# A change to a kernel

A Trainium2 kernel in raw Bass. Each change is traced through the code before it is run; then its result is given, and at the end why.

## The inputs

From the reference program:

~~~python
D_MODEL = 1024
BATCH = 1
SEQ = 128
DEPTH = 1
DEC_BATCH = 1
DEC_SEQ = 256
PAST_LEN = 128
GRID_W = 64
EPS = 1e-6
N_MOD = 6
A_HEADS = 8
A_HEAD_DIM = 64
A_V_DIM = 2 * A_HEAD_DIM
A_QK_W = A_HEADS * 2 * A_HEAD_DIM
A_V_W = A_HEADS * A_V_DIM
Q_BLOCK = 128
ROPE_BASE = 10000.0
S_INNER = 2 * D_MODEL
S_HEADDIM = 64
S_HEADS = S_INNER // S_HEADDIM
S_GROUPS = 4
S_HPG = S_HEADS // S_GROUPS
S_STATE = 128
S_CONV = 3
S_CHUNK = 128
S_CONV_CH = S_INNER + 2 * S_GROUPS * S_STATE
N_EXPERTS = 16
EC_FACTOR = 2
D_FF = 2 * D_MODEL
IN_SIZES = (A_QK_W, A_QK_W, A_V_W, S_INNER, S_CONV_CH, 2 * S_HEADS, 2 * D_MODEL)
IN_SPLIT = tuple(sum(IN_SIZES[:i + 1]) for i in range(len(IN_SIZES) - 1))
IN_WIDTH = sum(IN_SIZES)
kernel_name = 'hybrid_diffattn_ssd_ec_diffusion_step'
~~~

The reference program's inputs, by name, type and shape:

~~~text
x_prompt: float32 [1, 128, 1024]
x_sample: float32 [1, 256, 1024]
cache_k: float32 [1, 1, 128, 8, 128]
cache_v: float32 [1, 1, 128, 8, 128]
state_ssd: float32 [1, 1, 2, 32, 64, 128]
c: float32 [1, 1024]
c_ctx: float32 [1024]
w_ada: float32 [1, 1024, 6144]
b_ada: float32 [1, 6144]
g_pre_mix: float32 [1, 1024]
g_post_mix: float32 [1, 1024]
g_pre_ffn: float32 [1, 1024]
g_post_ffn: float32 [1, 1024]
w_in: float32 [1, 1024, 10304]
lam_q1: float32 [1, 64]
lam_k1: float32 [1, 64]
lam_q2: float32 [1, 64]
lam_k2: float32 [1, 64]
w_subln: float32 [1, 128]
conv_w: float32 [1, 3, 3072]
conv_b: float32 [1, 3072]
dt_bias: float32 [1, 2, 32]
a_log: float32 [1, 2, 32]
d_skip: float32 [1, 32]
w_ssd_norm: float32 [1, 2048]
w_o_attn: float32 [1, 1024, 1024]
w_o_ssd: float32 [1, 2048, 1024]
w_out: float32 [1, 1024, 1024]
w_router: float32 [1, 1024, 16]
w_gate: float32 [1, 16, 1024, 2048]
w_up: float32 [1, 16, 1024, 2048]
w_down: float32 [1, 16, 2048, 1024]
~~~

## The kernel

This version passes the check below. Parts that the changes do not touch are left out, as marked.

~~~python
import math
from contextlib import ExitStack
import numpy as np
import concourse.bass as bass
from concourse import mybir
F32 = mybir.dt.float32
U32 = mybir.dt.uint32
ALU = mybir.AluOpType
ACT = mybir.ActivationFunctionType
AX = mybir.AxisListType
P = 128
NT = 3
NTOK = NT * P
D = 1024
KT = D // P
EPS = 1e-6
CW = 512
A_HEADS, A_HD, A_VD = 8, 64, 128
# ... lines 19 to 55 left out
MIXER_CHUNKS = mixer_chunks()
# ... lines 57 to 123 left out
class Count:
    def __init__(self, eng, sem):
        self.eng, self.sem, self.n = eng, sem, 0
    def do(self, ins):
        self.n += 1
        return ins.then_inc(self.sem, 1)
    def settle(self):
        self.eng.wait_ge(self.sem, self.n)
def build(nc, t_in, t_out, consts, scratch):
    ctx = ExitStack()
    with ctx:
        arena = ctx.enter_context(nc.sbuf_tensor("arena", [P, 53184], F32))
        psum = ctx.enter_context(nc.psum_tensor("psum", [P, 8, 512], F32))
        sems = {}
        def sem(name):
            if name not in sems:
                sems[name] = ctx.enter_context(nc.semaphore(name))
            return sems[name]
        def at(kib, *shape):
            n = int(np.prod(shape))
            off = int(kib * 256)
            assert off + n <= 53184, (kib, shape)
            v = arena[:, off:off + n]
            if len(shape) == 1:
                return v
            names = "abcd"[:len(shape)]
            return v.rearrange(f"p ({' '.join(names)}) -> p {' '.join(names)}",
                               **{k: s for k, s in zip(names[1:], shape[1:])})
# ... lines 152 to 181 left out
        mergedT = at(122, KT, NTOK)
# ... lines 183 to 218 left out
        vT = at(162, 4, D)
# ... lines 220 to 232 left out
        x = at(110, NT, D)
# ... lines 234 to 247 left out
        y = at(134, NT, D)
# ... lines 249 to 252 left out
        idx_s, idx_p = at(154, NE * CAP_S), at(99, NE * CAP_P)
        x2T = at(146, KT, NTOK)
        xe0 = at(162, KT, GE, HALF)
        stage_s, stage_p = at(146, D), at(150, D)
        sq_out = at(166, D)
        ysq_out = at(162, 2, CW)
        h_sb = at(156, 2, 2 * P)
# ... lines 260 to 265 stand in the diff
        diag = at(203.75, 2, 4, P)
        yg = at(178, NT, D)
        mod_rows = at(89.25, 2, CW)
        weight_slot = {0: slots[0], 1: slots[1], 2: slots[2], 3: slots[3], "a": slots[4], "b": at(134, KT, CW),
                       "c": early_7, "d": at(153, KT, CW), "e": at(170, KT, CW)}
        last_sq = at(32, 2, NT, CW)
        mixer_w, expert_w, dt_cols = t_in["mixer_chunks"], t_in["expert_chunks"], t_in["dt_columns"]
        NM = len(MIXER_CHUNKS)
        chunk_no = {c[0]: n for n, c in enumerate(MIXER_CHUNKS)}
        chunk_slot = [c[4] for c in MIXER_CHUNKS]
        slot_load = [chunk_slot[:n].count(s_) for n, s_ in enumerate(chunk_slot)]
        last_in_slot = [max([m for m in range(n) if chunk_slot[m] == s_], default=None) for n, s_ in enumerate(chunk_slot)]
        AT = {}
# ... lines 279 to 294 left out
        TILES = (1, 2, 0)
        pieces = [("index", "s"), ("index", "p"), ("turn", 0), ("turn", 1), ("turn", 2)]
# ... lines 297 to 301 left out
        def y_sq(t, half):
            n = {0: 44, 1: 28, 2: 30}[t] + half
            return stat[:, n:n + 1]
# ... lines 305 to 322 left out
        def _(pe):
            n_p, n_x, n_f, n_t = [0], [0], [0], [0]
            x_ring = [4, 4, 0]
            AT["chunk_end"] = {}
            def p_written():
                pe.wait_ge(sem("p_free"), n_p[0])
            def x_written():
                pe.wait_ge(sem("x_free"), n_x[0])
            def p_bank(k=1):
                n = n_p[0]
                n_p[0] += k
                if n + k > 4:
                    pe.wait_ge(sem("p_free"), n + k - 4)
                return psum[:, n % 4] if k == 1 else None
            def p_done(mm):
                mm.then_inc(sem("p_ready"), 1)
            def x_bank():
                n = n_x[0]
                n_x[0] += 1
                first, size, since = x_ring
                if n - since >= size:
                    pe.wait_ge(sem("x_free"), n - size + 1)
                return psum[:, first + (n - since) % size]
            def x_ring_is(first, size):
                x_written()
                x_ring[:] = first, size, n_x[0]
            def x_done(mm):
                mm.then_inc(sem("x_ready"), 1)
            def chunk(*key):
                n = chunk_no[key]
                slot = chunk_slot[n]
                pe.wait_ge(sem(f"w_in_slot{slot}"), 16 * (slot_load[n] + 1))
                return weight_slot[slot]
            def chunk_used(key, signal="p_ready", value=None):
                AT["chunk_end"][chunk_no[key]] = (signal, n_p[0] if value is None else value)
            def cm_tile(key, ct):
                w = chunk(*key)
                b = p_bank()
# ... lines 361 to 363 left out
                p_done(mm)
                if ct == 3:
                    chunk_used(key)
            def tm_tile(key, t):
                w = chunk(*key)
                b = p_bank()
# ... lines 370 to 372 left out
                p_done(mm)
                if t == 2:
                    chunk_used(key)
            def ada(n, b):
                w = chunk("ada", n)
# ... lines 378 to 382 left out
            def ada_cm(j):
                pe.wait_ge(sem(ada_at[j][0]), ada_at[j][1])
                b = x_bank()
# ... lines 386 to 388 left out
                x_done(mm)
                AT["ada_x"].append(n_x[0])
            def first_ada(n):
                p_done(ada(n, p_bank()))
                chunk_used(("ada", n))
                ada_at.append(("p_free", n_p[0]))
            ada_at = []
            AT["ada_x"] = []
            def transposes(blocks):
                b = x_bank()
                at_ = 0
                for src in blocks:
                    rows, width = src.shape[0], int(np.prod(src.shape[1:]))
                    mm = pe.transpose(b[0:width, at_:at_ + rows], src, ident[0:rows, 0:rows])
# ... lines 403 to 426 left out
                    pe.wait_ge(sem("p_free"), first_n + ct - 3)
# ... lines 428 to 464 left out
            pe.wait_ge(sem("p_free"), dt_at)
# ... lines 466 to 530 left out
                        pe.wait_ge(sem("x_free"), btm_at)
# ... lines 532 to 557 left out
                        pe.wait_ge(sem("x_free"), hT1_at)
# ... lines 559 to 575 left out
            pe.wait_ge(sem("x_free"), cm_at[5])
# ... lines 577 to 583 left out
            pe.wait_ge(sem("x_free"), cm_at[10])
            for ct in range(4):
                pe.wait_ge(sem("p_free"), gs + ct + 1)
# ... lines 587 to 589 left out
            pe.wait_ge(sem("vector_sum"), 3)
            for ct in range(4):
                pe.wait_ge(sem("p_free"), gs + 4 + ct + 1)
# ... lines 593 to 596 left out
            pe.wait_ge(sem("vector_sum"), 4)
            for ct in range(4):
                pe.wait_ge(sem("p_free"), gs + 8 + ct + 1)
# ... lines 600 to 602 left out
            pe.wait_ge(sem("vector_sum"), 6)
# ... lines 604 to 606 left out
            pe.wait_ge(sem("vector_sum"), 7)
# ... lines 608 to 612 left out
            pe.wait_ge(sem("vector_sum"), 8)
# ... lines 614 to 642 left out
            AT["v0"] = n_p[0]
# ... lines 644 to 646 left out
            v0, v1w = chunk("v", 0), chunk("v", 1)
            def v_part(b, a, w):
                for k in range(4):
                    mm = pe.matmul(b[:, :], a[:, k, :], w[:, k, :], start=k == 0, stop=k == 3)
                return mm
            p_done(v_part(p_bank(), h1T[:, 0:4, P:2 * P], v0[:, 0:4]))
            p_done(v_part(p_bank(), h1T[:, 4:8, P:2 * P], v0[:, 4:8]))
            pe.wait_ge(sem("vector_sum"), 11)
            p_done(v_part(p_bank(), v_s1, v_t1))
            pe.wait_ge(sem("vector_sum"), 15)
            p_done(v_part(p_bank(), v_s3, v1w[:, 0:4]))
            fill("q", 0)
            p_done(v_part(p_bank(), v_s2, v_t2))
            fill("k", 0)
            pe.wait_ge(sem("vector_sum"), 16)
            p_done(v_part(p_bank(), h1T[:, 4:8, 2 * P:3 * P], v0[:, 4:8]))
            chunk_used(("v", 0))
            x_done(v_part(x_bank(), v_s4, v1w[:, 4:8]))
            chunk_used(("v", 1), "x_ready", n_x[0])
            AT["v"] = n_p[0]
            assert n_p[0] % 2 == 0
            AT["attn"] = n_p[0]
            pe.wait_ge(sem("p_free"), AT["v"])
# ... lines 670 to 673 left out
            def scores(i):
                h, t = pairs[i]
                k0, kn = (0, P) if t == 0 else (P, NTOK)
                n = n_p[0]
# ... lines 678 to 680 left out
                p_bank(2)
                for m in range(2):
                    r = slice(m * A_HD, (m + 1) * A_HD)
                    mm = pe.matmul(psum[:, (n + m) % 4, 0:kn], qT[r, h, t * P:(t + 1) * P],
                                   kT[r, h, k0:k0 + kn], start=True, stop=True)
                    p_done(mm)
            def out_of_attn(ct, ks):
                w = chunk("o_attn", ct // 4)
# ... lines 689 to 696 left out
            for i in range(NA + 2):
# ... lines 698 to 701 left out
                if 1 <= i <= NA:
# ... lines 703 to 705 left out
                    aT_at.append(n_x[0])
                if i in middle:
                    fill(*middle[i])
                if i == NA:
                    AT["attn_end"] = n_p[0]
                if i >= NA:
                    ct = i - NA
                    n = n_p[0]
                    p_bank()
                    o_bank[ct] = n % 4
                    pe.wait_ge(sem("x_free"), o_at[NA - 4])
                    out_of_attn(ct, range(KT - 1))
                if 1 <= i <= NA:
                    h, t = pairs[i - 1]
                    pe.wait_ge(sem("x_free"), aT_at[i - 1])
                    b = x_bank()
# ... lines 722 to 725 left out
                    x_done(mm)
                if 2 <= i <= NA + 1:
                    pe.wait_ge(sem("on_ready"), i - 1)
                    transposes([o_sb[:, (i - 2) % 4, :]])
                    o_at.append(n_x[0])
# ... lines 731 to 734 left out
            def spread(n):
                pe.wait_ge(sem("diag_ready"), 4 * (n + 1))
                b = x_bank()
                x_done(pe.matmul(b[:, :], ones, diag[:, n % 2].rearrange("p q r -> p (q r)"), start=True, stop=True))
            AT["oTa"] = n_x[0]
            AT["aT_last"] = aT_at[-1]
            x_ring_is(4, 4)
            for j in range(2):
                for ct in range(4 * j, 4 * j + 4):
                    if ct >= 2:
                        n = n_p[0]
                        p_bank()
# ... lines 747 to 750 left out
                    p_done(mm)
# ... lines 752 to 755 left out
            b = x_bank()
            x_done(pe.matmul(b[:, 0:2 * NE], ones, wr_bias.rearrange("p c e -> p (c e)"), start=True, stop=True))
            pe.wait_ge(sem("merged_ready"), 2 * KT)
            AT["w_out"] = []
            def x_to_cm(t, j):
                pe.wait_ge(sem("xnew_ready"), 2 * TILES.index(t) + j + 1)
                transposes([x[:, t, k * P:(k + 1) * P] for k in range(4 * j, 4 * j + 4)])
                x2_at[t, j] = n_x[0]
            def router(t):
                b = x_bank()
                for k in range(KT):
                    if k % 4 == 0:
                        pe.wait_ge(sem("x_free"), x2_at[t, k // 4])
                    mm = pe.matmul(b[:, 0:NE], x2T[:, k, t * P:(t + 1) * P], wr_scaled[:, min(t, 1), k, :],
                                   start=k == 0, stop=k == KT - 1)
                x_done(mm)
# ... lines 772 to 780 stand in the diff
                        between[k]()
                    mm = pe.matmul(b[:, :], mergedT[:, k, t * P:(t + 1) * P], w_o[:, k, :],
                                   start=k == 0, stop=k == KT - 1)
                p_done(mm)
# ... lines 785 to 800 stand in the diff
            def sample_part(b, q, k):
                for t in (1, 2):
# ... lines 803 to 811 stand in the diff
            pe.wait_ge(sem("idx_ready"), 1)
            b = x_bank()
            x_done(pe.matmul(b[:, 0:GE * CAP_S], ones[0:NE, :], idx0_s[0:NE, :], start=True, stop=True))
            x_to_cm(0, 0)
            x_to_cm(0, 1)
            router(0)
            AT["routed"] = n_x[0]
            ada_cm(11)
            pe.wait_ge(sem("yg_ready"), 6)
            pe.wait_ge(sem("S0_ready"), 2)
            first_bank = p_bank()
# ... lines 823 to 828 left out
            p_done(mm)
            b = p_bank()
            for q in range(4):
                mm = sample_part(b, q, 4 + q)
            p_done(mm)
            pe.wait_ge(sem("idx_ready"), 2)
            b = x_bank()
            x_done(pe.matmul(b[:, 0:GE * CAP_P], ones[0:NE, :], idx0_p[0:NE, :], start=True, stop=True))
            pe.wait_ge(sem("S0_ready"), 3)
            for half in range(2):
                b = p_bank() if half else x_bank()
# ... lines 840 to 842 left out
                (p_done if half else x_done)(mm)
            pe.wait_ge(sem("p_free"), n_p[0] - 1)
            first_half_at = n_x[0]
            pe.wait_ge(sem("x_free"), first_half_at)
            pe.wait_ge(sem("pads_zero"), 1)
            def piece(kind, n):
# ... lines 849 to 852 left out
                if kind == "index":
# ... lines 854 to 856 left out
                elif kind == "turn" and n < 2:
# ... lines 858 to 860 left out
                elif kind == "turn":
# ... lines 862 to 865 left out
                elif kind == "xe_s":
# ... lines 867 to 869 left out
                elif kind == "xe_p":
# ... lines 871 to 881 left out
            def combine(g, half):
# ... lines 883 to 888 left out
                for n, t in enumerate(TILES):
                    bank = combine_banks(g)[half][n]
                    cols_ = slice(half * CW, (half + 1) * CW)
                    if t:
                        mm = pe.matmul(psum[:, bank, :], Gt_s[:, g, (t - 1) * P:t * P], stage_s[:, cols_], start=not final, stop=True)
                    else:
                        mm = pe.matmul(psum[:, bank, :], Gt_p[:, g, :], stage_p[:, cols_], start=not final, stop=True)
                    mm.then_inc(sem("comb_ready"), 1)
            def first_expert():
# ... lines 898 to 904 left out
                for c in range(EC):
# ... lines 906 to 910 left out
                    elif c < 7:
                        pe.wait_ge(sem(f"ff_slot{c - 1}"), 16)
                        w = slots[c - 1]
                    elif c == 7:
                        pe.wait_ge(sem("ff_early7"), 16)
                        w = early_7
                    elif c < 10:
# ... lines 918 to 930 left out
                    for k in range(KT):
                        if c == 0:
                            w_k = early_0a[:, k] if k < 6 else early_0b[:, k - 6]
                        elif c == 8:
                            w_k = early_8a[:, k] if k < 6 else early_8b[:, k - 6]
                        elif c == 9:
# ... lines 937 to 1075 left out
        def _(sp):
            sp.dma_start(x_cm.rearrange("p k n -> p (k n)"), t_in["x_cm"]).then_inc(sem("x_in"), 16)
            sp.dma_start(vecs, t_in["vectors"]).then_inc(sem("vec_in"), 16)
            def used(*key):
                name, value = AT["chunk_end"][chunk_no[key]]
                sp.wait_ge(sem(name), value)
            def load_first(half, name):
                sp.dma_start(slots[0][:, 4 * half:4 * half + 4].rearrange("p k n -> p (k n)"),
                             mixer_w[chunk_no["x", 4], :, 4 * half * CW:4 * (half + 1) * CW]).then_inc(sem(name), 16)
            for n in range(NM - 1):
# ... lines 1086 to 1094 left out
                    sp.wait_ge(sem("x_ready"), AT["y_over"])
                elif n == chunk_no["v", 1]:
                    sp.wait_ge(sem("p_ready"), AT["s1_used"])
                    sp.wait_ge(sem("vector_sum"), 5)
                if m is not None:
                    name, value = AT["chunk_end"][m]
                    sp.wait_ge(sem(name), value)
                sp.dma_start(weight_slot[slot].rearrange("p k n -> p (k n)"), mixer_w[n]).then_inc(sem(f"w_in_slot{slot}"), 16)
# ... lines 1103 to 1131 left out
            sp.wait_ge(sem("x_ready"), AT["aT_last"])
# ... lines 1133 to 1150 left out
            sp.wait_ge(sem("x_free"), AT["routed"])
# ... lines 1152 to 1192 left out
        def _(pool):
# ... lines 1194 to 1198 left out
            def store(dst, src, waits):
                pool.wait_ge(sem(waits[0]), waits[1])
                n_store[0] += 1
                pool.dma_start(dst, src).then_inc(sem("stored"), 16)
            pool.wait_ge(sem("ms_ready"), 1)
            pool.tensor_tensor(stat[:, 0:3], stat[:, 4:7], stat[:, 40:43], ALU.pow).then_inc(sem("rstd_ready"), 1)
            pool.wait_ge(sem("x_free"), AT["csT"])
# ... lines 1206 to 1226 left out
                    pool.wait_ge(sem("x_ready"), AT["y"][u - 2])
# ... lines 1228 to 1245 left out
            pool.tensor_tensor(t1, b12, b11, ALU.subtract).then_inc(sem("pool_sum"), 1)
            n_b = slot_load[chunk_no["o_ssd", 3]] + 1
            pool.wait_ge(sem("w_in_slotb"), 16 * n_b)
            pool.wait_ge(sem("vector_sum"), 1)
            pool.tensor_tensor(weight_slot[2][:, 0:4], weight_slot[2][:, 0:4], weight_slot["b"][:, 0:4], ALU.add)\
                .then_inc(sem("pool_sum"), 1)
            pool.wait_ge(sem("p_ready"), AT["v0"] + 1)
# ... lines 1253 to 1262 left out
            pool.wait_ge(sem("p_ready"), AT["scores"][-1])
# ... lines 1264 to 1269 left out
            pool.wait_ge(sem("x_ready"), AT["routed"])
# ... lines 1271 to 1279 left out
        def _(act):
            n_p, n_t, n_c = [0], [0], [0]
            use_of_conv = []
            def p_take():
                n = n_p[0]
                n_p[0] += 1
                act.wait_ge(sem("p_ready"), n + 1)
                return psum[:, n % 4]
            def p_free(ins):
                return ins.then_inc(sem("p_free"), 1)
# ... lines 1290 to 1295 left out
            act.activation(cond_t[:, 0:16], vec_a[:, 80:96], ACT.Tanh, scale=0.5).then_inc(sem("cond_t"), 1)
# ... lines 1297 to 1302 left out
                    act.wait_ge(sem("x_ready"), AT["ada_x"][j - 2])
# ... lines 1304 to 1311 left out
            def conv_in(i, ch):
# ... lines 1313 to 1318 left out
                act.wait_ge(sem("p_free"), n_p[0])
# ... lines 1320 to 1326 left out
            def z_in(g, t):
                b = p_take()
                p_free(act.activation(zs2[:, g % 2, t, :], b[:, :], ACT.Copy, scale=0.5))
                return n_p[0]
            def z_tanh(g, t, n):
                act.wait_ge(sem("p_free"), n)
                t_write()
                act.activation(th, zs2[:, g % 2, t, :], ACT.Tanh).then_inc(sem("t_ready"), 1)
            def items(todo):
                prev = None
                for it in [*todo, None]:
# ... lines 1338 to 1342 left out
                    elif it and it[0] == "z":
                        nxt = (z_tanh, it[1], it[2], z_in(it[1], it[2]))
                    elif it:
                        b = p_take()
                        p_free(act.activation(gsT[:, it[1], :], b[:, 0:NTOK], ACT.Tanh, scale=0.5))
# ... lines 1348 to 1356 left out
            for q in range(2):
                rows = slice(64 * q, 64 * q + 64)
# ... lines 1359 to 1372 left out
            def distances(u):
                g, t = units[u]
                for d in range(2):
                    n = 2 * u + d
                    act.wait_ge(sem(f"cs_in{n % 4}"), 16 * (n // 4 + 1))
                    for h in range(S_HPG):
                        e_ = ebuf[:, n % 4, h, :]
                        last = act.activation(e_, e_, ACT.Identity, scale=-1.0,
                                              bias=cs[:, t, 32 * d + 8 * g + h:32 * d + 8 * g + h + 1])
                    last.then_inc(sem("d_ready"), 1)
            def decays(u):
# ... lines 1384 to 1386 left out
                act.activation(e_, e_, ACT.Exp, scale=-1.0).then_inc(sem("e_ready"), 1)
                act.wait_ge(sem("x_free"), AT["cb"][u])
                for h in range(S_HPG):
                    last = act.activation(ebuf[:, 2 * (u % 2) + 1, h, :], cbm[:, u % 2, 0, :], ACT.Copy,
                                          scale=dt[:, t, 8 * g + h:8 * g + h + 1])
# ... lines 1392 to 1397 left out
            for u, (g, t) in enumerate(units):
# ... lines 1399 to 1404 left out
                act.activation(junk, y1[:, u % 2, :], ACT.Square, accum_out=stat[:, 36 + u % 2:37 + u % 2]).then_inc(sem("ysq_ready"), 1)
            for dst in (v1, proj4, v5):
                if dst is v5:
                    act.wait_ge(sem("ssd_over"), 1)
                for ct in range(4):
                    b = p_take()
                    p_free(act.activation(dst[:, ct], b[:, 0:HT], ACT.Copy, scale=0.5))
            n_f, n_rope = [0], [0]
            def filled(kind, n):
# ... lines 1414 to 1429 left out
                elif kind == "ga":
                    last = act.activation(gaT[:, n, :], b[:, 0:NTOK], ACT.Tanh, scale=0.5)
                else:
                    act.wait_ge(sem("x_ready"), AT["ada_x"][n - 2])
                    last = act.activation(mod_rows[:, n % 2, :], b[:, :], ACT.Copy)
                last.then_inc(sem("f_free"), 1)
            act.wait_ge(sem("merged_ready"), KT)
# ... lines 1437 to 1439 left out
            n_p[0] = AT["v"]
            filled("q", 0)
            filled("k", 0)
            def exps(i):
# ... lines 1444 to 1447 left out
                for m in range(2):
                    b = p_take()
                    p_free(act.activation(prob[:, i % 2, m, 0:kn], b[:, 0:kn], ACT.Exp, scale=A_HD ** -0.5,
                                          bias=neg_max[:, i % 2, m:m + 1], accum_out=row_sum[:, i % 2, m:m + 1]))
# ... lines 1452 to 1455 left out
                if i in middle:
                    filled(*middle[i])
                if i in ending:
                    filled(*ending[i])
            for i in range(KT):
                b = p_take()
# ... lines 1462 to 1470 stand in the diff
                m = TILES.index(t)
                act.wait_ge(sem("xnew_ready"), 2 * m + 2)
                if m:
                    act.wait_ge(sem("xsq_ready"), m)
                act.activation(sq_out, x[:, t, :], ACT.Square, scale=D ** -0.5, accum_out=stat[:, 32 + t:33 + t])\
                   .then_inc(sem("xsq_ready"), 1)
            def l_exp(t):
# ... lines 1478 to 1488 stand in the diff
            y_square(0, 0)
            y_square(0, 1)
            b = p_take()
            p_free(act.activation(late_row, b[:, :], ACT.Copy))
            x_square(0)
            def to_experts(half, cnd, o, cap):
                b = p_take()
                n_ = GE * cap
                for q in range(4):
                    k = 4 * half + q
                    last = act.activation(xe0[:, k, :, o:o + cap], b[:, q * n_:(q + 1) * n_].rearrange("p (e c) -> p e c", c=cap),
                                          ACT.Identity, scale=aff2[:, k, cnd:cnd + 1], bias=aff2[:, KT + k, cnd:cnd + 1])
# ... lines 1501 to 1506 left out
            def diagonals(n):
# ... lines 1508 to 1510 left out
                for q in range(4):
                    act.activation(diag[:, n % 2, q, :], ident, ACT.Copy,
                                   scale=gpost[:, KT + 4 * j + q, cnd:cnd + 1]).then_inc(sem("diag2_ready"), 1)
            def staged(e, bank, width, c0, qs=(0, 1)):
                i = e % GE
                for q in qs:
                    for dst, lo in ((stage_s, 0), (stage_p, CAP_S)):
                        cp = act.activation(dst[CAP_S * i:CAP_S * (i + 1), c0 + q * width:c0 + (q + 1) * width],
# ... lines 1519 to 1546 left out
            for j in range(2):
                for n, t in enumerate(TILES):
                    act.wait_ge(sem("comb_ready"), done + 3 * j + n + 1)
                    of = psum[:, combine_banks(NE // GE - 1)[j][n], :]
                    act.activation(last_sq[:, j, t, :], of, ACT.Square, scale=D ** -0.5,
                                   accum_out=y_sq(t, j)).then_inc(sem("last_sq_ready"), 1)
        @block.vector
        def _(dve):
            c = Count(dve, sem("dve_step"))
            n_x, n_t, n_c = [0], [0], [0]
            x_ring = [4, 4, 0]
            z_at = {}
            def x_take():
                n = n_x[0]
                n_x[0] += 1
                dve.wait_ge(sem("x_ready"), n + 1)
                first, size, since = x_ring
                return psum[:, first + (n - since) % size]
            def x_free(ins):
                return ins.then_inc(sem("x_free"), 1)
            def link(ins):
                c.do(ins)
                c.settle()
            def x_settle():
                dve.wait_ge(sem("x_free"), n_x[0])
# ... lines 1572 to 1588 left out
            b = x_take()
            x_free(dve.tensor_scalar(stat[:, 4:7], b[:, 0:3], 1.0 / D, EPS, ALU.mult, ALU.add))
# ... lines 1591 to 1596 left out
            by_rstd = x_take()[:, 0:NTOK].unsqueeze(1).broadcast_to([P, 4, NTOK])
# ... lines 1598 to 1600 left out
            def ada_cm(s):
                j = ADA_ORDER[s]
                m4 = mod[:, 4 * j:4 * j + 4, :]
                b = x_take()
# ... lines 1605 to 1608 left out
            def affine(dst, sc, sh, gain, lo=0, n=KT):
                dve.scalar_tensor_tensor(dst[:, lo:lo + n, :], mod[:, sc + lo:sc + lo + n, :], 1.0,
                                         wide(vec_a[:, gain + lo:gain + lo + n], 2), ALU.add, ALU.mult)
                return dve.tensor_copy(dst[:, KT + lo:KT + lo + n, :], mod[:, sh + lo:sh + lo + n, :])
# ... lines 1613 to 1632 left out
            dve.wait_ge(sem("x_ready"), n_x[0])
# ... lines 1634 to 1702 left out
            dve.wait_ge(sem("x_ready"), n_x[0])
            dve.tensor_tensor(tmp_a, t_tot, cs, ALU.subtract).then_inc(sem("cs_ready"), 1)
# ... lines 1705 to 1815 left out
            dve.wait_ge(sem("p_free"), AT["gs"])
# ... lines 1817 to 1822 left out
            dve.wait_ge(sem("p_ready"), gs + 4)
            for half in range(2):
                ks = slice(4 * half, 4 * half + 4)
                dve.tensor_tensor(weight_slot[0][:, ks], weight_slot[0][:, ks], weight_slot[2][:, ks], ALU.subtract)\
                   .then_inc(sem("vector_sum"), 1)
            dve.wait_ge(sem("w_in_slotb"), 16 * (slot_load[chunk_no["o_ssd", 3]] + 1))
            dve.wait_ge(sem("vector_sum"), 2)
            dve.tensor_tensor(weight_slot[2][:, 4:8], weight_slot[2][:, 4:8], weight_slot["b"][:, 4:8], ALU.add)\
               .then_inc(sem("vector_sum"), 1)
            dve.wait_ge(sem("pool_sum"), 1)
            dve.tensor_tensor(b12, b22, b12, ALU.subtract).then_inc(sem("vector_sum"), 1)
            dve.tensor_tensor(t2, b22, t1, ALU.subtract).then_inc(sem("vector_sum"), 1)
            dve.tensor_tensor(slots[4], weight_slot["b"], weight_slot[0], ALU.subtract).then_inc(sem("vector_sum"), 1)
            for i in range(4):
                dve.wait_ge(sem("p_free"), gs + 4 + i + 1)
                link(dve.tensor_tensor(proj4[:, i], proj4[:, i], v1[:, i], ALU.add))
                merge(i, 0, proj4[:, i])
            dve.wait_ge(sem("p_ready"), gs + 8)
            dve.wait_ge(sem("vector_sum"), 5)
            dve.tensor_tensor(b21, b21, t2, ALU.subtract).then_inc(sem("vector_sum"), 1)
            dve.wait_ge(sem("vector_sum"), 6)
            dve.tensor_tensor(weight_slot[1], weight_slot[1], slots[4], ALU.subtract).then_inc(sem("vector_sum"), 1)
            dve.wait_ge(sem("p_free"), gs + 12)
            for i in range(4):
# ... lines 1847 to 1852 left out
                c.do(dve.tensor_tensor(v5[:, i], v5[:, i], v1[:, i], ALU.add))
                merge(4 + i, HT, c22[:, i % 2])
            for i in range(4):
# ... lines 1856 to 1859 left out
                merge(4 + i, 0, proj4[:, i]).then_inc(sem("merged_ready"), 1)
            c.settle()
            for i in range(4):
# ... lines 1863 to 1865 left out
                merge(i, HT, v5[:, i]).then_inc(sem("merged_ready"), 1)
            x_ring[:] = 5, 3, n_x[0]
            n_rope = [0]
            def rope(kind, h):
                i = n_rope[0]
                n_rope[0] += 1
                dst = qT[:, h, P:NTOK] if kind == "q" else kT[:, h, 2 * P:4 * P]
                dve.wait_ge(sem("partner_ready"), i + 1)
                c.do(dve.tensor_tensor(dst, rope_raw[:, i % 2, :], cos_t, ALU.mult))
                c.do(dve.tensor_tensor(rope_tmp, rope_partner[:, i % 2, :], sin_t, ALU.mult))
                c.settle()
                dve.tensor_tensor(dst, dst, rope_tmp, ALU.add).then_inc(sem("rope_done"), 1)
# ... lines 1878 to 1880 left out
            def row_maxima(i):
                n = AT["scores"][i]
                dve.wait_ge(sem("p_ready"), n + 2)
# ... lines 1884 to 1887 left out
            def mix(j):
                n = keys(j)
                dve.wait_ge(sem("p_free"), AT["scores"][j] + 2)
                link(dve.reciprocal(inv_sum[:, j % 2, :], row_sum[:, j % 2, :]))
                c.do(dve.tensor_tensor(inv_sum[:, j % 2, 1:2], inv_sum[:, j % 2, 1:2], lam_t[:, 4:5], ALU.mult))
# ... lines 1893 to 1895 left out
            def v_token(n):
                dve.wait_ge(sem("p_ready"), AT["v0"] + n + 1)
                return psum[:, (AT["v0"] + n) % 4]
            def v_sum(n, dst, a, b):
                dve.tensor_tensor(dst, a, b, ALU.add if n == 11 else ALU.subtract).then_inc(sem("vector_sum"), 1)
            v0, v1w = weight_slot[2], weight_slot[3]
            a11, a12 = h1T[:, 0:4, P:2 * P], h1T[:, 4:8, P:2 * P]
            a21, a22 = h1T[:, 0:4, 2 * P:NTOK], h1T[:, 4:8, 2 * P:NTOK]
            c11, c12 = [vT[:, 2, j * CW:(j + 1) * CW] for j in range(2)]
            c21, c22v = [vT[:, 3, j * CW:(j + 1) * CW] for j in range(2)]
            for key in (("v", 0), ("v", 1)):
                n = chunk_no[key]
                dve.wait_ge(sem(f"w_in_slot{chunk_slot[n]}"), 16 * (slot_load[n] + 1))
            v_sum(9, v_t1, v1w[:, 0:4], v0[:, 0:4])
            dve.wait_ge(sem("vector_sum"), 9)
# ... lines 1911 to 1913 left out
            dve.wait_ge(sem("vector_sum"), 12)
            v_sum(13, v_s2, a22, v_s3)
            dve.wait_ge(sem("vector_sum"), 13)
# ... lines 1917 to 1919 left out
            dve.wait_ge(sem("p_free"), AT["v0"] + 2)
            dve.tensor_copy(c12, v_token(2)[:, :]).then_inc(sem("p_free"), 1)
            dve.wait_ge(sem("p_free"), AT["v0"] + 3)
            dve.tensor_tensor(c11, v_token(3)[:, :], c12, ALU.add).then_inc(sem("p_free"), 1)
            v_sum(16, v0[:, 4:8], v0[:, 4:8], v_t2)
            dve.tensor_copy(c22v, v_token(4)[:, :]).then_inc(sem("p_free"), 1)
            dve.tensor_copy(c21, v_token(5)[:, :]).then_inc(sem("p_free"), 1)
            rope("q", 0)
            dve.tensor_tensor(c12, v_token(6)[:, :], c12, ALU.add).then_inc(sem("p_free"), 1)
            dve.wait_ge(sem("p_free"), AT["v0"] + 7)
            link(dve.tensor_tensor(c21, c21, c12, ALU.add))
            c.do(dve.tensor_tensor(c12, c12, c22v, ALU.add))
            link(dve.tensor_tensor(c22v, c22v, c21, ALU.add))
            rope("k", 0)
            dve.tensor_tensor(c21, v_token(7)[:, :], c21, ALU.add).then_inc(sem("p_free"), 1)
            b = x_take()
            x_free(dve.tensor_tensor(c12, b[:, :], c12, ALU.add))
            row_maxima(0)
            for i in range(NA + 2):
                if i + 1 < NA:
                    row_maxima(i + 1)
                if 1 <= i <= NA:
                    j = i - 1
                    b = x_take()
# ... lines 1944 to 1946 left out
                if 1 <= i <= NA:
                    j = i - 1
                    b = x_take()
# ... lines 1950 to 1953 left out
                    dve.tensor_tensor_reduce(out=o_junk, in0=o_sb[:, j % 4, :], in1=o_sb[:, j % 4, :],
                                             scale=1.0 / A_VD, scalar=EPS, op0=ALU.mult, op1=ALU.add,
                                             accum_out=stat[:, 16 + j % 4:17 + j % 4]).then_inc(sem("oms_ready"), 1)
                if 2 <= i <= NA + 1:
                    h, t = divmod(i - 2, NT)
                    b = x_take()
# ... lines 1960 to 1971 left out
            x_ring[:] = 4, 4, n_x[0]
# ... lines 1973 to 1975 left out
            for cnd in range(2):
                c.do(dve.tensor_tensor(wr_scaled[:, cnd], wr, wide(aff2[:, 0:KT, cnd], NE), ALU.mult))
                c.do(dve.tensor_tensor(wr_shift[:, cnd], wr, wide(aff2[:, KT:2 * KT, cnd], NE), ALU.mult))
            c.settle()
# ... lines 1980 to 1983 left out
                                      None, ALU.mult).then_inc(sem("diag_ready"), 1)
            def merge(i):
                dve.wait_ge(sem("p_free"), AT["attn_end"] + i + 1)
                tv = proj_tmp[:, i % 2, :]
                link(dve.scalar_tensor_tensor(tv, gaT[:, i, :], 1.0, tv, ALU.add, ALU.mult))
                dve.tensor_tensor(mergedT[:, i, :], mergedT[:, i, :], tv, ALU.add).then_inc(sem("merged_ready"), 1)
# ... lines 1990 to 1998 stand in the diff
                    if not half:
                        diagonals(n + 2)
# ... lines 2001 to 2025 stand in the diff
                                             ALU.mult, ALU.add).then_inc(sem("xnew_ready"), 1)
            def x_mean(t):
                dve.wait_ge(sem("xsq_ready"), TILES.index(t) + 1)
                dve.tensor_scalar(stat[:, 4 + t:5 + t], stat[:, 32 + t:33 + t], EPS, None, ALU.add).then_inc(sem("ms3_ready"), 1)
            def x_turned(t, j):
                b = x_take()
                x_free(dve.tensor_copy(x2T[:, 4 * j:4 * j + 4, t * P:(t + 1) * P], b[:, :].rearrange("p (k n) -> p k n", n=P)))
            def logits(t):
                dve.wait_ge(sem("pow_done"), pw[0] + 2 * TILES.index(t) + 2)
                b = x_take()
                x_free(dve.scalar_tensor_tensor(lg[:, t, :], b[:, 0:NE], stat[:, t:t + 1], l_bias[:, min(t, 1), :], ALU.mult, ALU.add))
                x_settle()
                link(dve.tensor_reduce(l_max[:, t:t + 1], lg[:, t, :], AX.X, ALU.max))
                dve.tensor_scalar(lg[:, t, :], lg[:, t, :], l_max[:, t:t + 1], None, ALU.subtract).then_inc(sem("lgm_ready"), 1)
            def affinity(t):
                dve.wait_ge(sem("lge_ready"), TILES.index(t) + 1)
# ... lines 2042 to 2044 left out
                a_ = affT[0:NE, lo:lo + n]
                m8 = mx8[0:NE, o + 8 * r:o + 8 * r + 8]
                link(dve.max(m8, a_))
                link(dve.max_index(idx_u[0:NE, o + 8 * r:o + 8 * r + 8], m8, a_))
                if more:
                    link(dve.match_replace(a_, m8, a_, -1.0))
            def columns(dst, experts, o, cap):
# ... lines 2052 to 2067 stand in the diff
            affinity(1)
            x_turned(2, 0)
            x_turned(2, 1)
            logits(2)
            affinity(2)
            gated(0, 0)
            b = x_take()
            x_free(dve.tensor_copy(affT[0:NE, P:NTOK], b[0:NE, 0:2 * P]))
            x_settle()
            for r in range(4):
                best(P, 2 * P, CAP_P, r, r < 3)
            link(dve.tensor_copy(idx_f[0:NE, CAP_P:CAP], idx_u[0:NE, CAP_P:CAP]))
            columns(idx0_s, GE, CAP_P, CAP_S)
            y_mean(0)
            gated(0, 1)
            x_new(0)
            b = x_take()
# ... lines 2085 to 2089 left out
            x_turned(0, 0)
            x_turned(0, 1)
            x_mean(0)
            logits(0)
            ada_cm(11)
            affinity(0)
            b = x_take()
# ... lines 2097 to 2102 left out
            b = x_take()
# ... lines 2104 to 2107 left out
            b = x_take()
# ... lines 2109 to 2120 left out
            def piece(kind, n):
# ... lines 2122 to 2124 left out
                if kind == "index" and n == "s":
# ... lines 2126 to 2132 left out
                elif kind == "index":
# ... lines 2134 to 2137 left out
                elif kind == "turn" and n < 2:
                    last = dve.tensor_copy(Gt_s[:, 2 * n:2 * n + 2, :].rearrange("p j t -> p (j t)"), b[:, :])
                elif kind == "turn":
                    last = dve.tensor_copy(Gt_p.rearrange("p j t -> p (j t)"), b[:, :])
                elif kind == "xe_s":
                    last = dve.tensor_scalar(xeT[:, n, :, 0:CAP_S], b[:, 0:(NE - GE) * CAP_S].rearrange("p (e c) -> p e c", c=CAP_S),
                                             aff2[:, n, 1:2], aff2[:, KT + n, 1:2], ALU.mult, ALU.add)
                elif kind == "xe_p":
# ... lines 2146 to 2150 left out
                else:
                    last = dve.tensor_copy(Gb[:, n // 2, (n % 2) * CW:(n % 2 + 1) * CW], b[:, :])
# ... lines 2153 to 2156 left out
            def combined(g, half):
                for n, t in enumerate(TILES):
# ... lines 2159 to 2210 left out
            def times_gate(n, half):
                t, cols_ = TILES[n], slice(half * CW, (half + 1) * CW)
# ... lines 2213 to 2267 left out
~~~

## The check

Each version is built for the chip and then run in the instruction-level simulator with its race detector on. The run must end, and the outputs must be finite and agree with the reference within bounds. A version can fail by a data race, a semaphore race, a deadlock, NaN or inf, wrong values, a read of memory that it has not written, or a refusal by the build. The simulator fills memory that was never written with NaN and refuses most reads of bytes that still belong to an earlier tile.

## Change 1, to the kernel above

~~~diff
--- before.py
+++ after.py
@@ -260,6 +260,10 @@
         sg = at(158, 2, 2 * P)
         h_wide, sg_wide = at(156, CW), at(158, CW)
         late_row = at(160, CW)
+        w_t1, w_t2, w_t3 = at(146, 4, CW), at(154, 4, CW), at(162, 4, CW)
+        w_s3, w_s1 = at(134, 4, P), at(136, 4, P)
+        m11, m12 = mergedT[:, 0:4, 2 * P:NTOK], mergedT[:, 4:8, 2 * P:NTOK]
+        m21, m22 = mergedT[:, 0:4, P:2 * P], mergedT[:, 4:8, P:2 * P]
         Gb = at(170, 2, D)
         xeT = at(178, KT, NE - GE, CAP)
         Gt_p, Gt_s = at(196, 4, P), at(198, 4, 2 * P)
@@ -772,9 +776,6 @@
             x2_at = {}
             def mixer_out(t, j, between={}):
                 w_o = chunk("out", j)
-                n = 2 * TILES.index(t) + j
-                if n >= 4:
-                    pe.wait_ge(sem("yg_ready"), n - 3)
                 b = p_bank()
                 for k in range(KT):
                     if k in between:
@@ -785,16 +786,24 @@
                 AT["w_out"].append(n_p[0])
                 if t == TILES[-1]:
                     chunk_used(("out", j))
-            mixer_out(1, 0)
-            mixer_out(1, 1)
-            mixer_out(2, 0)
-            x_to_cm(1, 0)
-            x_to_cm(1, 1)
-            mixer_out(2, 1)
-            router(1)
-            def turn_sample():
-                x_to_cm(2, 0)
-                x_to_cm(2, 1)
+            AT["w0"] = n_p[0]
+            w0, w1 = chunk("out", 0), chunk("out", 1)
+            p_done(v_part(p_bank(), m11, w0[:, 0:4]))
+            pe.wait_ge(sem("vector_sum"), 20)
+            p_done(v_part(p_bank(), w_s3, w_t3))
+            p_done(v_part(p_bank(), m12, w0[:, 4:8]))
+            pe.wait_ge(sem("vector_sum"), 21)
+            p_done(v_part(p_bank(), w_s1, w_t1))
+            pe.wait_ge(sem("vector_sum"), 22)
+            p_done(v_part(p_bank(), w_s3, w_t2))
+            pe.wait_ge(sem("vector_sum"), 23)
+            p_done(v_part(p_bank(), m22, w_t1))
+            pe.wait_ge(sem("vector_sum"), 24)
+            x_done(v_part(x_bank(), w_s1, w1[:, 4:8]))
+            AT["w_x"] = n_x[0]
+            def turn(t):
+                x_to_cm(t, 0)
+                x_to_cm(t, 1)
             def sample_affinity():
                 pe.wait_ge(sem("affin_ready"), 2)
                 transposes([affin[:, 1, :], affin[:, 2, :]])
@@ -803,9 +812,9 @@
                     mm = pe.matmul(b[:, q * P:(q + 1) * P], x[:, t, k * P:(k + 1) * P], S0_s[:, t - 1, :],
                                    start=t == 1, stop=t == 2)
                 return mm
-            mixer_out(0, 0, {2: turn_sample, 6: lambda: router(2)})
-            mixer_out(0, 1, {2: sample_affinity})
-            pe.wait_ge(sem("yg_ready"), 3)
+            mixer_out(0, 0, {3: lambda: turn(1), 6: lambda: turn(2)})
+            router(1)
+            mixer_out(0, 1, {2: lambda: router(2), 7: sample_affinity})
             p_done(ada(11, p_bank()))
             chunk_used(("ada", 11))
             ada_at.append(("p_free", n_p[0]))
@@ -1462,9 +1471,12 @@
                 if i >= 2:
                     act.wait_ge(sem("merged_ready"), KT + i - 1)
                 p_free(act.activation(proj_tmp[:, i % 2, :], b[:, 0:NTOK], ACT.Copy, scale=0.5))
+            def y_square_of(t, j, signal, value):
+                act.wait_ge(sem(signal), value)
+                act.activation(ysq_out[:, j, :], y[:, t, j * CW:(j + 1) * CW], ACT.Square, scale=D ** -0.5,
+                               accum_out=y_sq(t, j)).then_inc(sem("ysq_done"), 1)
             def y_square(t, j):
-                if t != TILES[0]:
-                    act.wait_ge(sem("p_free"), n_p[0] - 1)
+                act.wait_ge(sem("p_free"), n_p[0])
                 b = p_take()
                 p_free(act.activation(ysq_out[:, j, :], b[:, :], ACT.Square, scale=D ** -0.5, accum_out=y_sq(t, j)))
             def x_square(t):
@@ -1478,11 +1490,12 @@
                 act.wait_ge(sem("lgm_ready"), TILES.index(t) + 1)
                 act.activation(lg[:, t, :], lg[:, t, :], ACT.Exp, accum_out=l_sum[:, t:t + 1]).then_inc(sem("lge_ready"), 1)
             act.wait_ge(sem("x_free"), AT["oTa"])
-            y_square(1, 0)
-            y_square(1, 1)
+            y_square_of(2, 0, "p_free", AT["w0"] + 3)
+            y_square_of(1, 1, "vector_sum", 25)
+            y_square_of(1, 0, "p_free", AT["w0"] + 6)
+            n_p[0] = AT["w0"] + 6
+            y_square_of(2, 1, "x_free", AT["w_x"])
             x_square(1)
-            y_square(2, 0)
-            y_square(2, 1)
             x_square(2)
             l_exp(1)
             l_exp(2)
@@ -1990,9 +2003,24 @@
             dve.wait_ge(sem("stored"), 32 * S_GROUPS + 16 + 16 * (P // 16))
             diagonals(0)
             diagonals(1)
+            def w_sum(n, dst, a, b):
+                dve.tensor_tensor(dst, a, b, ALU.add if n in (21, 25) else ALU.subtract).then_inc(sem("vector_sum"), 1)
+            w0, w1 = weight_slot[chunk_slot[chunk_no["out", 0]]], weight_slot[chunk_slot[chunk_no["out", 1]]]
             for half in range(2):
                 for i in range(4 * half, 4 * half + 4):
                     merge(i)
+                    if i == 4:
+                        for j in range(2):
+                            n = chunk_no["out", j]
+                            dve.wait_ge(sem(f"w_in_slot{chunk_slot[n]}"), 16 * (slot_load[n] + 1))
+                        w_sum(17, w_t1, w1[:, 0:4], w0[:, 0:4])
+                    elif i == 5:
+                        dve.wait_ge(sem("vector_sum"), 17)
+                        w_sum(18, w_t2, w1[:, 4:8], w_t1)
+                    elif i == 6:
+                        w_sum(19, w_t3, w1[:, 4:8], w1[:, 0:4])
+                        dve.wait_ge(sem("merged_ready"), KT + 7)
+                        w_sum(20, w_s3, m11, m21)
                 for n in (2 * half, 2 * half + 1):
                     b = x_take()
                     x_free(dve.tensor_copy(Gb[:, n // 2, (n % 2) * CW:(n % 2 + 1) * CW], b[:, :]))
@@ -2001,25 +2029,31 @@
             b = x_take()
             x_free(dve.tensor_copy(l_bias, b[:, 0:2 * NE].rearrange("p (c e) -> p c e", e=NE)))
             dve.wait_ge(sem("merged_ready"), 2 * KT)
+            w_sum(21, w_s1, m21, m22)
             x_settle()
             dve.memset(lam_t[:, 6:7], 0.0).then_inc(sem("attn_over"), 1)
             dve.wait_ge(sem("x_again"), 32)
+            def sample_gated(t, j, n):
+                dve.wait_ge(sem("ysq_done"), n)
+                cols_ = slice(j * CW, (j + 1) * CW)
+                dve.tensor_tensor(y[:, t, cols_], y[:, t, cols_], Gb[:, 1, cols_], ALU.mult).then_inc(sem("yg_ready"), 1)
             def gated(t, j):
-                n = 2 * TILES.index(t) + j
-                at_ = AT["w_out"][n]
+                at_ = AT["w_out"][j]
                 dve.wait_ge(sem("p_free"), at_)
                 cols_ = slice(j * CW, (j + 1) * CW)
                 dve.tensor_tensor(y[:, t, cols_], psum[:, (at_ - 1) % 4], Gb[:, min(t, 1), cols_], ALU.mult)\
                    .then_inc(sem("yg_ready"), 1)
             def y_mean(t):
-                m = TILES.index(t)
-                dve.wait_ge(sem("p_free"), AT["w_out"][2 * m + 1])
+                if t:
+                    dve.wait_ge(sem("ysq_done"), 2 + t)
+                else:
+                    dve.wait_ge(sem("p_free"), AT["w_out"][1])
                 dve.tensor_scalar(stat[:, 24 + t:25 + t], y_sq(t, 0), EPS, y_sq(t, 1), ALU.add, ALU.add)\
                    .then_inc(sem("ms2_ready"), 1)
             def x_new(t):
                 m = TILES.index(t)
                 dve.wait_ge(sem("pow_done"), pw[0] + 2 * m + 1)
-                dve.wait_ge(sem("yg_ready"), 2 * m + 2)
+                dve.wait_ge(sem("yg_ready"), (3, 4, 6)[m])
                 for j in range(2):
                     cols_ = slice(j * CW, (j + 1) * CW)
                     dve.scalar_tensor_tensor(x[:, t, cols_], y[:, t, cols_], stat[:, 20 + t:21 + t], x[:, t, cols_],
@@ -2052,16 +2086,40 @@
                 iv = idx_f[0:NE, o:o + cap].unsqueeze(1).broadcast_to([NE, experts, cap])
                 dve.tensor_tensor(dst[0:NE, :].rearrange("p (e c) -> p e c", c=cap), iv,
                                   wide(ident[0:NE, 0:experts], cap), ALU.mult).then_inc(sem("idx_ready"), 1)
-            gated(1, 0)
-            gated(1, 1)
+            def w_token(n):
+                dve.wait_ge(sem("p_ready"), AT["w0"] + n + 1)
+                return psum[:, (AT["w0"] + n) % 4]
+            c21, c22w = [y[:, 1, j * CW:(j + 1) * CW] for j in range(2)]
+            c11, c12 = [y[:, 2, j * CW:(j + 1) * CW] for j in range(2)]
+            dve.wait_ge(sem("p_free"), AT["w0"])
+            dve.tensor_copy(c12, w_token(0)[:, :]).then_inc(sem("p_free"), 1)
+            dve.tensor_copy(c21, w_token(1)[:, :]).then_inc(sem("p_free"), 1)
+            w_sum(22, w_s3, m22, w_s3)
+            dve.wait_ge(sem("p_free"), AT["w0"] + 1)
+            dve.tensor_tensor(c11, w_token(2)[:, :], c12, ALU.add).then_inc(sem("p_free"), 1)
+            dve.tensor_copy(c22w, w_token(3)[:, :]).then_inc(sem("p_free"), 1)
+            w_sum(23, w_t1, w0[:, 4:8], w_t2)
+            dve.wait_ge(sem("vector_sum"), 22)
+            w_sum(24, w_s1, m12, w_s3)
+            sample_gated(2, 0, 1)
+            dve.tensor_tensor(c12, w_token(4)[:, :], c12, ALU.add).then_inc(sem("p_free"), 1)
+            dve.wait_ge(sem("p_free"), AT["w0"] + 5)
+            link(dve.tensor_tensor(c21, c21, c12, ALU.add))
+            c.do(dve.tensor_tensor(c12, c12, c22w, ALU.add))
+            c.settle()
+            w_sum(25, c22w, c22w, c21)
+            dve.tensor_tensor(c21, w_token(5)[:, :], c21, ALU.add).then_inc(sem("p_free"), 1)
+            sample_gated(1, 1, 2)
+            sample_gated(1, 0, 3)
             y_mean(1)
+            b = x_take()
+            x_free(dve.tensor_tensor(c12, b[:, :], c12, ALU.add))
             x_new(1)
-            gated(2, 0)
+            sample_gated(2, 1, 4)
+            y_mean(2)
             x_mean(1)
             x_turned(1, 0)
             x_turned(1, 1)
-            gated(2, 1)
-            y_mean(2)
             x_new(2)
             logits(1)
             x_mean(2)
~~~

### Trace

1. The hunks, in order.
   - Names: `w_t1` 146–154 KiB, `w_t2` 154–162, `w_t3` 162–170, `w_s3` 134–136, `w_s1` 136–138, and the views `m11`..`m22` of `mergedT`.
   - PE `mixer_out`: loses the `yg_ready` wait.
   - PE body: six p-ring products and one x-ring product replace four `mixer_out` calls. `turn_sample` becomes `turn(t)`.
   - PE tail: `mixer_out(0, 0, {3: turn(1), 6: turn(2)})`, then `router(1)`, then `router(2)` and `sample_affinity` inside `mixer_out(0, 1)`. A `yg_ready` wait is gone.
   - ACT: `y_square_of` on `ysq_done`; `n_p[0]` is set to `AT["w0"] + 6`.
   - DVE merge loop: sums 17 to 20. DVE middle: sum 21, `sample_gated`, new counts in `gated`, `y_mean`, `x_new`.
   - DVE tail: the combination of the products, then `y_mean(2)` moved ahead of `x_mean(1)`.

2. Is the algebra right? Take A = [[m11, m12], [m21, m22]], with rows t=2 and t=1. Sums 17 to 19 are T1 = B12−B11, T2 = B22−T1, T3 = B22−B12. Sum 20 is S3 = A11−A21, sum 21 is S1, sum 22 is A22−S3 = S2, sum 23 is B21−T2 = −T4, and sum 24 is A12−S2 = S4. Tokens 0 to 5 are P1, P7, P2, P5, P6, −P4, and the x product is P3. `c11` = P1+P2, `c22w` = P5+(P7+P1+P6), `c21` = that U3 with −P4 added, `c12` = P1+P6+P5+P3. All four are Winograd's forms, with the right t and j in `y`.

3. Are the temporaries overwritten early? Sum 22 rewrites `w_s3` after `w_token(1)`, whose product read it. Sum 23 rewrites `w_t1` and sum 24 `w_s1` after `w_token(3)`. Sum 23 reads `w_t2`, written by sum 18; token 3 on PE waited `vector_sum` 21, so that is ordered. The Trainium skill's Vector engine page says the DRAIN does not make a same-engine read-after-write safe; the remaining pairs have `p_free` w0+1, w0+5, `link`, or `c.settle()` between them.

4. Does `p_free` keep one order of increments? DVE begins after `dve.wait_ge(sem("p_free"), AT["w0"])` and makes w0+1 to w0+6. ACT's next increment is in `y_square(0, 0)`, behind `act.wait_ge(sem("p_free"), n_p[0])` with w0+6. The two incrementers do not overlap.

5. Overlaps: `ysq_out` (162–166) lies on `w_t3`, but ACT writes it after `p_free` w0+3, which follows `w_token(1)`. `x2T` (146–158) lies on `w_t1` and `w_t2`; `x_turned(1, 0)` follows `w_token(5)`, the last reader. `w_s3` and `w_s1` lie in `y[:, 0]`, which `gated(0, *)` writes after all the products. What occupied 134–162 during attention, and which slots the `out` chunks use, is in left-out lines.

6. Do the `yg_ready` counts hold? `sample_gated` gives (2,0)=1, (1,1)=2, (1,0)=3, (2,1)=4, and `gated(0, *)` gives 5 and 6. `x_new` asks 3, 4, 6 for tiles 1, 2, 0. PE's removed wait of 3 kept p-ring reuse behind DVE's reads of `psum` in `gated`; now bank reuse for the first-half tokens goes by `p_free`. For the two t=0 outputs, `pe.wait_ge(sem("yg_ready"), 6)` is kept later; `p_bank()` for `ada(11)` takes w0+8, bank (w0+8)%4, while `w_out` tokens use (w0+6)%4 and (w0+7)%4, so the removal touches no live bank there.

7. Do PE and DVE still use the x ring in one order? Both sides pair by position: `x_bank()` counts `n_x` on PE, and `x_take()` counts its own `n_x` and waits `x_ready` n+1. Let X = `AT["w_x"]`.
   PE after X: `turn(1)` gives X+1 and X+2, `turn(2)` gives X+3 and X+4 (k=6 of the same `mixer_out`), `router(1)` gives X+5, `router(2)` X+6.
   So `x2_at[2, 0]` = X+3 and `x2_at[2, 1]` = X+4.

8. DVE after taking X: `x_turned(1, 0)` X+1, `x_turned(1, 1)` X+2, `x_new(2)`, then `logits(1)`, which does `b = x_take()` and so takes X+3. Next come `x_mean(2)`, `affinity(1)`, `x_turned(2, 0)` X+4, `x_turned(2, 1)` X+5, `logits(2)` X+6. The lines `affinity(1)`, `x_turned(2, 0)`, `x_turned(2, 1)`, `logits(2)` are unchanged, directly after the hunk.
   Before the change PE issued `x_to_cm(1,*)`, `router(1)`, `turn_sample`, `router(2)`, which matched. Now `logits(1)` reads the bank of the first transpose of x tile 2, and `x_turned(2, 1)` copies the bank of `router(1)`.

9. Does this hang first? `turn(2)` waits `xnew_ready` 4, given by `x_new(2)`, ahead of `logits(1)` on DVE. Positions X+1 to X+6 are produced and consumed in equal number, and `router(1)` waits only `x_free` X+1 and X+2. `lgm_ready`, `lge_ready` and the ACT chain move on. The printed waits show no cycle.

10. What does `router(2)` read? It waits `pe.wait_ge(sem("x_free"), x2_at[t, k // 4])`: X+3 for k=0..3. That count is now given by the `scalar_tensor_tensor` of `logits(1)`, not by `x_turned(2, 0)`. PE may then read `x2T[:, 0:4, 256:384]` while DVE has yet to finish `logits(1)`, `affinity(1)` (waiting on ACT's exponent) and then write that block. At k=4 the wait is X+4, given by `x_turned(2, 0)`, while the write of `x2T[:, 4:8, 256:384]` by `x_turned(2, 1)` is X+5. Nothing between holds `router(2)` back: `sample_affinity`, with its `affin_ready` wait, comes at k=7, after it. Both halves are unordered write and read of the same SBUF bytes.

11. Values are wrong too: the router logits of tile 1 are pieces of x, and half of tile 2's `x2T` holds router output with stale columns. These would be noticed only at the comparison. Step 10's race involves no rare timing, since no wait chain orders the accesses on any schedule, and the detector runs during execution. The forecast is a data race on `x2T` between `router(2)` on PE and `x_turned(2, *)` on DVE, with wrong values behind it.

Verdict before the run: it fails with a data race (chance of passing: 4 in 100).

### Result

The version failed with a data race.

~~~text
RaceCondition: Single-core race (core 0)
READ(arena) without proper synchronization with prior op WRITE(arena) which is DVE instruction #984, but this READ is only synchronized with DVE instructions through #978.
Prior Instruction I-8226 : DVE TensorCopy wait:S[x_ready]>=184 out=[dt.float32@arena_set+37632:[[53184, 128], [384, 4], [1, 128]]] in=[dt.float32@psum_set+2560:[[4096, 128], [1, 512]]]  update:S[x_free]++1
Current Instruction I-2234 :  PE Matmult wait:S[x_free]>=183 out=[dt.float32@psum_set+3584:[[4096, 128], [1, 16]]] in=[dt.float32@arena_set+26673:[[53184, 128], [1, 16]], dt.float32@arena_set+37632:[[53184, 128], [1, 128]]] start_tensor_calc=True stop_tensor_calc=False tile_size=(128, 128) tile_position=(0, 0) 
~~~

## Trying a fix

Steps 8 and 10 found this. PE's `x_free>=183` is X+3, so X is 180. The unordered write, waiting `x_ready>=184`, is `x_turned(2, 0)` at X+4; both name arena 37632, `x2T` block k=0, t=2. DVE must take `turn(2)` before `router(1)`, PE's new order.

~~~diff
--- before.py
+++ after.py
@@ -2122,9 +2122,9 @@
             x_turned(1, 1)
             x_new(2)
+            x_turned(2, 0)
+            x_turned(2, 1)
             logits(1)
             x_mean(2)
             affinity(1)
-            x_turned(2, 0)
-            x_turned(2, 1)
             logits(2)
             affinity(2)
~~~

DVE now takes X+1 and X+2 for tile 1, X+3 and X+4 for tile 2, then X+5 and X+6 for the logits, exactly as PE issues them. `router(2)`'s waits therefore cover both `x2T` writes. `x_new(2)` still precedes the new takes, so `turn(2)` gets `xnew_ready` 4 and no cycle appears. The four-bank ring stays in step. The remaining risk is a hidden fault in left-out lines or in the later values. Chance of passing: 87 in 100.

The patched version passed the check.

The run confirms that with DVE's takes in PE's order no race is reported and the outputs agree; the patched version was not run on a chip. The patch cures the fault and keeps the whole change. It gives up computing tile 1's logits on DVE before tile 2's turned blocks are copied. "DVE must take `turn(2)` before `router(1)`" holds while PE keeps its new order; by the code's counts PE could issue `router(1)` before `turn(2)` instead, which was not run.

## Why change 1 failed

The rule comes from the code: PE's `x_bank()` and DVE's `x_take()` pair x-ring tokens only by position, so both must issue them in one order. In the first kernel PE ran `router(1)` before `turn_sample`, matching DVE's `logits(1)` before `x_turned(2, 0)`.

A chip would be harmed: by the code's counts `logits(1)` reads transposed x as logits, whatever the timing, and no wait orders the `x2T` accesses.

The trace in hindsight. The forecast was right. Steps 7, 8 and 10 decided it. Step 3 is false in "the remaining pairs have `p_free` w0+1, w0+5, `link`, or `c.settle()` between them": sum 24's read of `w_s3` is held by the `vector_sum` 22 wait. Step 5 left the earlier occupants of 134 to 162 KiB and the `out` slots open on left-out lines; the patched version's run reports no fault there. Step 11's wrong values follow from the same mispairing, which the patched version does not have; the failing run stopped at the race, before any comparison of values.

To carry over. When a change reorders, adds or removes tokens on either side of a ring whose two sides count by position, list both sides' token numbers afresh and check which instruction now gives each count that a later wait relies on.
